# Mixer rescheduling: earlier attention slots, later V transposes, short-convolution taps computed after the h projection, group norms moved into the output projection

A Trainium2 kernel in Tile, reviewed for correctness before it was run.

## The reference

~~~python
import jax, jax.numpy as jnp
from jax import lax
import numpy as np
D_MODEL = 1024
BATCH = 1
SEQ = 512
DEPTH = 2
N_META = 16
MIX_WIDTH = D_MODEL
ATTN_WIDTH = MIX_WIDTH // 2
CONV_WIDTH = MIX_WIDTH - ATTN_WIDTH
HEAD_DIM = 64
N_Q_HEADS = ATTN_WIDTH // HEAD_DIM
N_KV_HEADS = 2
GROUP = N_Q_HEADS // N_KV_HEADS
KV_WIDTH = N_KV_HEADS * HEAD_DIM
CONV_GROUPS = 8
CONV_K = 3
WINDOW = 128
BLOCK = 128
LEAD_PAD = BLOCK - N_META
ROPE_THETA = 500000.0
ROT_DIM = HEAD_DIM // 4
D_FF = 4 * D_MODEL
IN_WIDTH = ATTN_WIDTH + 2 * KV_WIDTH + 3 * CONV_WIDTH
EPS = 1e-6
kernel_name = 'hymba_swa_sink_shortconv_sandwich'
def rmsnorm(x, g):
    x32 = x.astype(jnp.float32)
    y = x32 * lax.rsqrt(jnp.mean(x32 * x32, axis=-1, keepdims=True) + EPS)
    return y.astype(x.dtype) * g.astype(x.dtype)
def rope_tables(n_pos):
    pos = jnp.arange(n_pos, dtype=jnp.float32)
    inv_freq = jnp.power(jnp.float32(ROPE_THETA), -jnp.arange(0, ROT_DIM, 2, dtype=jnp.float32) / ROT_DIM)
    ang = pos[:, None] * inv_freq[None, :]
    return jnp.cos(ang), jnp.sin(ang)
def partial_rope(t, cos, sin):
    half = ROT_DIM // 2
    t32 = t[..., :ROT_DIM].astype(jnp.float32)
    t1, t2 = t32[..., :half], t32[..., half:]
    c, s = cos[None, :, None, :], sin[None, :, None, :]
    rot = jnp.concatenate([t1 * c - t2 * s, t2 * c + t1 * s], axis=-1).astype(t.dtype)
    return jnp.concatenate([rot, t[..., ROT_DIM:]], axis=-1)
def sliding_window_gqa_sinks(q, k, v, sink):
    bsz, L = q.shape[0], q.shape[1]
    pad = ((0, 0), (LEAD_PAD, 0), (0, 0), (0, 0))
    q, k, v = jnp.pad(q, pad), jnp.pad(k, pad), jnp.pad(v, pad)
    Lp = L + LEAD_PAD
    nb = Lp // BLOCK
    qb = q.reshape(bsz, nb, BLOCK, N_KV_HEADS, GROUP, HEAD_DIM)
    def band(t):
        tb = t.reshape(bsz, nb, BLOCK, N_KV_HEADS, HEAD_DIM)
        prev = jnp.pad(tb, ((0, 0), (1, 0), (0, 0), (0, 0), (0, 0)))[:, :-1]
        return jnp.concatenate([prev, tb], axis=2)
    kw, vw = band(k), band(v)
    s = jnp.einsum('bnqhgd,bnkhd->bnhgqk', qb, kw,
                   preferred_element_type=jnp.float32) * (HEAD_DIM ** -0.5)
    blk = jnp.arange(nb)[:, None, None]
    qpos = blk * BLOCK + jnp.arange(BLOCK)[None, :, None]
    kpos = (blk - 1) * BLOCK + jnp.arange(2 * BLOCK)[None, None, :]
    mask = (kpos <= qpos) & (qpos - kpos < WINDOW) & (kpos >= LEAD_PAD)
    s = jnp.where(mask[None, :, None, None], s, -jnp.inf)
    sk = sink.astype(jnp.float32).reshape(1, 1, N_KV_HEADS, GROUP, 1, 1)
    m = jnp.maximum(jnp.max(s, axis=-1, keepdims=True), sk)
    e = jnp.exp(s - m)
    p = e / (jnp.sum(e, axis=-1, keepdims=True) + jnp.exp(sk - m))
    o = jnp.einsum('bnhgqk,bnkhd->bnqhgd', p.astype(v.dtype), vw)
    return o.reshape(bsz, Lp, N_Q_HEADS * HEAD_DIM)[:, LEAD_PAD:]
def short_gated_conv(b_gate, c_gate, h, w):
    u = c_gate * h
    y = lax.conv_general_dilated(u, w[:, None, :].astype(u.dtype), window_strides=(1,),
                                 padding=[(CONV_K - 1, 0)],
                                 dimension_numbers=('NWC', 'WIO', 'NWC'),
                                 feature_group_count=CONV_WIDTH)
    return b_gate * y
def setup_inputs(seed: int = 0) -> dict:
    key = jax.random.key(seed)
    ks = jax.random.split(key, 16)
    f32 = jnp.float32
    def nrm(k, shape, scale):
        return jax.random.normal(k, shape, f32) * scale
    def gain(k, shape):
        return 1.0 + 0.05 * jax.random.normal(k, shape, f32)
    return {
        'x': nrm(ks[0], (BATCH, SEQ, D_MODEL), 1.0),
        'meta_tokens': nrm(ks[1], (N_META, D_MODEL), 1.0),
        'mix_pre_g': gain(ks[2], (DEPTH, D_MODEL)),
        'w_in': nrm(ks[3], (DEPTH, D_MODEL, IN_WIDTH), D_MODEL ** -0.5),
        'conv_w': nrm(ks[4], (DEPTH, CONV_K, CONV_WIDTH), CONV_K ** -0.5),
        'sinks': nrm(ks[5], (DEPTH, N_Q_HEADS), 0.5),
        'attn_out_g': gain(ks[6], (DEPTH, ATTN_WIDTH)),
        'conv_out_g': gain(ks[7], (DEPTH, CONV_WIDTH)),
        'w_out': nrm(ks[8], (DEPTH, MIX_WIDTH, D_MODEL), MIX_WIDTH ** -0.5),
        'mix_post_g': gain(ks[9], (DEPTH, D_MODEL)),
        'mlp_pre_g': gain(ks[10], (DEPTH, D_MODEL)),
        'w_up': nrm(ks[11], (DEPTH, D_MODEL, D_FF), D_MODEL ** -0.5),
        'w_down': nrm(ks[12], (DEPTH, D_FF, D_MODEL), D_FF ** -0.5),
        'mlp_post_g': gain(ks[13], (DEPTH, D_MODEL)),
    }
def reference(x, meta_tokens, mix_pre_g, w_in, conv_w, sinks, attn_out_g, conv_out_g,
              w_out, mix_post_g, mlp_pre_g, w_up, w_down, mlp_post_g):
    bsz = x.shape[0]
    meta = jnp.broadcast_to(meta_tokens[None].astype(x.dtype), (bsz, N_META, D_MODEL))
    h = jnp.concatenate([meta, x], axis=1)
    L = h.shape[1]
    cos, sin = rope_tables(L)
    s_q = ATTN_WIDTH
    s_k = s_q + KV_WIDTH
    s_v = s_k + KV_WIDTH
    s_b = s_v + CONV_WIDTH
    s_c = s_b + CONV_WIDTH
    for l in range(DEPTH):
        a = rmsnorm(h, mix_pre_g[l])
        proj = a @ w_in[l]
        q = proj[..., :s_q].reshape(bsz, L, N_Q_HEADS, HEAD_DIM)
        k = proj[..., s_q:s_k].reshape(bsz, L, N_KV_HEADS, HEAD_DIM)
        v = proj[..., s_k:s_v].reshape(bsz, L, N_KV_HEADS, HEAD_DIM)
        b_gate = proj[..., s_v:s_b]
        c_gate = proj[..., s_b:s_c]
        hc = proj[..., s_c:]
        q = partial_rope(q, cos, sin)
        k = partial_rope(k, cos, sin)
        y_attn = sliding_window_gqa_sinks(q, k, v, sinks[l])
        y_conv = short_gated_conv(b_gate, c_gate, hc, conv_w[l])
        y = jnp.concatenate([rmsnorm(y_attn, attn_out_g[l]),
                             rmsnorm(y_conv, conv_out_g[l])], axis=-1)
        h = h + rmsnorm(y @ w_out[l], mix_post_g[l])
        a = rmsnorm(h, mlp_pre_g[l])
        f = jnp.square(jax.nn.relu(a @ w_up[l])) @ w_down[l]
        h = h + rmsnorm(f, mlp_post_g[l])
    return h[:, N_META:]
_drawn_inputs = setup_inputs
def setup_inputs(seed=0):
    import zlib
    import numpy as np
    out = dict(_drawn_inputs(seed))
    spreads = {}
    factors = {'sinks': 8.0}
    for name, (base, spread) in spreads.items():
        noise = np.random.default_rng([zlib.crc32(name.encode()), seed]).standard_normal(out[name].shape)
        drawn = base * np.exp(spread * noise) if base else spread * noise
        out[name] = __import__('jax').numpy.asarray(drawn.astype(out[name].dtype))
    for name, factor in factors.items():
        out[name] = (out[name] * factor).astype(out[name].dtype)
    return out
~~~

## The kernel before

This version passed the check below.

~~~python
from contextlib import ExitStack
import numpy as np
import concourse.bass as bass
from concourse import mybir
from concourse._compat import with_exitstack
F32 = mybir.dt.float32
F32R = mybir.dt.float32r
AF = mybir.ActivationFunctionType
ALU = mybir.AluOpType
P = 128
D = 1024
KT = D // P
NM = 16
L = 528
LP = 640
PAD = 112
NCH = 4
CAP, PCAP = 7, 5
NA = 5
SCORES_AT = 7
PERIODS = (2, 3, 2, 3, 2, 2, 2, 2)
EPS = 1e-6
NEG = -1.0e30
RA = (0, 272)
RB = (272, 528)
XA = (16, 272)
G_PRE, G_ATT, G_CONV, G_POST, G_MPRE, G_MPOST, G_CW, G_N = 0, 8, 12, 16, 24, 32, 40, 52
@with_exitstack
def trunk_kernel(ctx, tc, xT, gains, sinkb, sinkm, rope, masks, maskm, ident_in, w_in, w_out, w_up, w_down, outT):
    nc = tc.nc
    ACT, DVE, POOL, PE = nc.scalar, nc.vector, nc.gpsimd, nc.tensor
    ACT.preload_act_table_set("natural_log_exp_and_others")
    cp = ctx.enter_context(tc.tile_pool(name="cp", bufs=1))
    wp = ctx.enter_context(tc.tile_pool(name="wp", bufs=1))
    tp = ctx.enter_context(tc.tile_pool(name="tp", bufs=1))
    pp = ctx.enter_context(tc.tile_pool(name="pp", bufs=8, space=bass.MemoryType.PSUM))
    def bank():
        return pp.tile([P, 512], F32, tag="ps", name="ps")
    def tmp(w=272):
        return tp.tile([P, 272], F32, tag="t", name="t", bufs=8)[:, :w]
    h = cp.tile([P, KT, L], F32, name="h")
    z = cp.tile([P, KT, L], F32, name="z")
    a_hi = cp.tile([P, KT, L], F32R, name="a_hi")
    a_lo = cp.tile([P, KT, L], F32R, name="a_lo")
    f_hi = cp.tile([P, KT, L], F32R, name="f_hi")
    f_lo = cp.tile([P, KT, L], F32R, name="f_lo")
    k_hi = cp.tile([P, 2, LP], F32R, name="k_hi")
    k_lo = cp.tile([P, 2, LP], F32R, name="k_lo")
    vv = cp.tile([P, 5, 2, P], F32R, name="vv")
    gt = cp.tile([P, 2, G_N], F32, name="gt")
    sb = cp.tile([P, 2, 8], F32, name="sb")
    sm = cp.tile([64, 2, 2], F32, name="sm")
    rt = cp.tile([P, L], F32, name="rt")
    ct, st, r2, sws = z[:, 4, :], z[:, 5, :], z[:, 7, :], (z[:, 6, :], z[:, 3, :], z[:, 2, :])
    qm = cp.tile([P, 2, 64], F32R, name="qm")
    mk = cp.tile([P, 256], F32, name="mk")
    mkm = cp.tile([64, NM], F32, name="mkm")
    tx = cp.tile([P, 3, 4, L // 2], F32R, name="tx")
    ident = cp.tile([P, P], F32, name="ident")
    ones = cp.tile([P, 2, P], F32, name="ones")
    epst = cp.tile([P, 4], F32, name="epst")
    blocks = []
    for l in range(2):
        blocks += [("in", l, 512), ("in", l, 640)]
        blocks += [("in", l, P * j) for j in range(4)]
        for jp in range(2):
            for base in (1280, 1792, 768):
                blocks += [("in", l, base + 256 * jp + 128 * m) for m in range(2)]
        blocks += [("out", l, m) for m in range(8)]
        for c in range(NCH):
            if c:
                blocks += [("upx", l, (8 * c + 2 * m, n)) for m in range(4) for n in range(7)]
            else:
                blocks += [("up", l, 8 * c + m) for m in range(8)]
            blocks += [("down", l, (c, m)) for m in range(8)]
    size = lambda i: 1 if blocks[i][0] == "upx" else 2
    prepared = []
    last_load = []
    used = [0]
    done = [0]
    taken = [0]
    cap = [CAP]
    def half():
        return wp.tile([P, 4, P], F32, tag="wraw", name="wraw", bufs=5)
    def cast(raw, hi, lo):
        ACT.activation(hi, raw, AF.Copy)
        DVE.tensor_tensor(lo, raw, hi.bitcast(F32), ALU.subtract)
    pair = {}
    def prep_pair(l, m, n):
        if n == 0:
            for name, k, mm in (("A11", 0, m), ("A21", 0, m + 1), ("A22", 4, m + 1), ("A12", 4, m)):
                pair[name] = half()
                nc.sync.dma_start(pair[name], w_up[l].rearrange("(k p) m -> p k m", p=P)[:, k:k + 4, P * mm:P * mm + P])
        flat = lambda t: t.rearrange("p k m -> p (k m)")
        f = wp.tile([P, KT, P], F32R, tag="w", name="wf", bufs=2 * CAP)
        if n == 1:
            pair["S1"], pair["S2"] = (utile()[:, :512].rearrange("p (k m) -> p k m", k=4) for _ in range(2))
            DVE.tensor_tensor(pair["S1"], pair["A21"], pair["A22"], ALU.add)
            DVE.tensor_tensor(pair["S2"], pair["A11"], pair["S1"], ALU.subtract)
        if n == 2:
            pair["S3"] = pair["A21"]
            DVE.tensor_tensor(pair["S3"], pair["A21"], pair["A11"], ALU.subtract)
        if n == 6:
            pair["S4"] = pair["S2"]
            DVE.tensor_tensor(pair["S4"], pair["A12"], pair["S2"], ALU.add)
        cast(pair[("A11", "S2", "S3", "S1", "A12", "A22", "S4")[n]], f[:, 0:4, :], f[:, 4:8, :])
        prepared.append((f[:, 0:4, :], f[:, 4:8, :]))
    def prep(beside=None):
        if len(prepared) == len(blocks):
            return
        taken[0] += size(len(prepared))
        kind, l, sub = blocks[len(prepared)]
        if kind == "upx":
            return prep_pair(l, *sub)
        hi = wp.tile([P, KT, P], F32R, tag="w", name="whi", bufs=2 * CAP)
        lo = wp.tile([P, KT, P], F32R, tag="w", name="wlo", bufs=2 * CAP)
        raws = []
        for i in range(2):
            raw = half()
            raws.append(raw)
            ks = slice(4 * i, 4 * i + 4)
            dma = nc.sync.dma_start
            if kind == "out":
                col = slice(P * sub, P * sub + P)
                if i == 0:
                    for g in range(2):
                        dma(raw[g * 64:(g + 1) * 64], w_out[l, g * 256:(g + 1) * 256, col].rearrange("(j p) m -> p j m", p=64))
                else:
                    dma(raw, w_out[l, 512:1024, col].rearrange("(k p) m -> p k m", p=P))
            elif kind == "down":
                c, m = sub
                dma(raw, w_down[l, c * 1024:(c + 1) * 1024, P * m:P * m + P].rearrange("(k p) m -> p k m", p=P)[:, ks, :])
            else:
                src, off = (w_in, sub) if kind == "in" else (w_up, P * sub)
                last_load[:] = [dma(raw, src[l].rearrange("(k p) m -> p k m", p=P)[:, ks, off:off + P])]
            if beside:
                beside[2 * i]()
                cast(raw, hi[:, ks, :], lo[:, ks, :])
                beside[2 * i + 1]()
        if not beside:
            for i in range(2):
                ks = slice(4 * i, 4 * i + 4)
                cast(raws[i], hi[:, ks, :], lo[:, ks, :])
        prepared.append((hi, lo))
    def wtile():
        used[0] += 1
        return used[0] - 1
    def wtiles(n):
        return [wtile() for _ in range(n)]
    def refill(most=9):
        while len(prepared) < len(blocks) and taken[0] + size(len(prepared)) <= 2 * cap[0] and most:
            prep()
            most -= 1
    def tile_done(most=9):
        taken[0] -= size(done[0])
        done[0] += 1
        refill(most)
    def mm3(ps, whi, wlo, ahi, alo, first, last, onto=False):
        PE.matmul(ps, whi, ahi, start=first, stop=False, skip_group_check=onto)
        PE.matmul(ps, whi, alo, start=False, stop=False, skip_group_check=onto)
        PE.matmul(ps, wlo, ahi, start=False, stop=last, skip_group_check=onto)
    def mm2(ps, a, b, first, last):
        for n in range(2):
            PE.matmul(ps, a[n], b[n], start=first and n == 0, stop=last and n == 1)
    def mms(items, act, hooks={}):
        banks = [bank() for _ in items]
        items = [(prepared[w], r, ev) for w, r, ev in items]
        for k in range(KT):
            ahi, alo = act(k)
            for (w, (t0, t1), _), ps in zip(items, banks):
                mm3(ps[:, :t1 - t0], w[0][:, k, :], w[1][:, k, :], ahi[:, t0:t1], alo[:, t0:t1], k == 0, k == KT - 1)
            if k in hooks:
                hooks[k]()
        return [lambda ev=ev, ps=ps, n=t1 - t0: ev(ps[:, :n]) for (_, (t0, t1), ev), ps in zip(items, banks)]
    def gemm(item, act):
        for ev in mms([item], act):
            ev()
    def act_a(k):
        return a_hi[:, k, :], a_lo[:, k, :]
    def act_f(k):
        return f_hi[:, k, :], f_lo[:, k, :]
    def act_y(k):
        s = k + 4 if k < 4 else k - 4
        return f_hi[:, s, :], f_lo[:, s, :]
    def meansq(acc, which, more=None):
        n = acc.shape[1]
        ps = bank()[:, :n]
        PE.matmul(ps, ones[:, which, :], acc, start=True, stop=more is None)
        if more is not None:
            PE.matmul(ps, ones[:, which, :], more, start=False, stop=True)
        return ps
    def chain(w, out, eps=EPS):
        n = out.shape[1]
        ln, y0, t1 = tmp(n), tmp(n), tmp(n)
        i = 0 if eps else 3
        ACT.activation(ln, w, AF.Ln, scale=-2.0, bias=epst[:, i:i + 1])
        ACT.activation(y0, ln, AF.Exp, scale=-0.5)
        ACT.activation(t1, y0, AF.Square)
        DVE.scalar_tensor_tensor(t1, w, -0.5 * eps, t1, ALU.add, ALU.mult)
        DVE.scalar_tensor_tensor(out, t1, 1.5, y0, ALU.add, ALU.mult)
    def utile():
        return tp.tile([P, L + 2], F32, tag="u", name="u", bufs=2)
    def stile(n):
        return tp.tile([P, 272], F32, tag="s", name="s", bufs=2)[:, :n]
    pend = []
    def flush():
        while pend:
            pend.pop(0)()
    accs = {}
    held = set()
    last_sq = []
    def new_acc(name):
        accs[name] = tp.tile([P, L], F32, tag="acc", name="acc", bufs=2)
        held.discard(name)
    def add_sq(name, first, src, r, eng=None):
        t0, t1 = r
        acc = accs[name][:, t0:t1]
        if first and name not in held:
            ACT.activation(acc, src, AF.Square)
        else:
            sq = tmp(t1 - t0) if t1 - t0 <= 272 else utile()[:, :t1 - t0]
            ACT.activation(sq, src, AF.Square)
            return (eng or DVE).tensor_tensor(acc, acc, sq, ALU.add)
    def split(hi, lo, src):
        ACT.activation(hi, src, AF.Copy)
        DVE.tensor_tensor(lo, src, hi.bitcast(F32), ALU.subtract)
    def hold(name):
        new_acc(name)
        held.add(name)
    def pre_rstd(r, name):
        t0, t1 = r
        w = meansq(accs["h"][:, t0:t1], 0)
        if name not in held:
            hold(name)
        acc = accs[name][:, t0:t1]
        if name == "c":
            chain(w, rt[:, t0:t1])
            ACT.activation(acc, w, AF.Identity, scale=-8 * EPS, bias=epst[:, 2:3])
        else:
            ACT.activation(acc, w, AF.Square, scale=-2 * (8 * EPS) ** 0.5, bias=epst[:, 1:2])
    class Post:
        def __init__(self, l, col, r, nxt):
            self.l, self.col, self.r, self.nxt = l, col, r, nxt
            self.late = None
        def start(self):
            t0, t1 = self.r
            self.s = stile(t1 - t0)
            chain(meansq(accs["z"][:, t0:t1], 0, last_sq.pop() if last_sq else None), self.s, EPS if self.col == G_POST else 0.0)
            held.discard("z")
        def step(self, k):
            t0, t1 = self.r
            hk = h[:, k, t0:t1]
            t = tmp(t1 - t0)
            c = self.col + k
            if self.col == G_POST or self.nxt is None:
                self.dve = DVE.tensor_tensor(t, z[:, k, t0:t1], self.s, ALU.mult)
            else:
                self.dve = DVE.scalar_tensor_tensor(t, z[:, k, t0:t1], gt[:, self.l, c:c + 1], self.s, ALU.mult, ALU.mult)
            DVE.tensor_tensor(hk, hk, t, ALU.add)
            if self.nxt is None:
                self.store(nc.sync, k)
                return
            l2, c2 = self.nxt
            g = gt[:, l2, c2 + k:c2 + k + 1]
            self.act = ACT.activation(a_hi[:, k, t0:t1], hk, AF.Copy, scale=g)
            add_sq("h", k == 0, hk, self.r)
            self.flush()
            def late():
                DVE.scalar_tensor_tensor(a_lo[:, k, t0:t1], hk, g, a_hi[:, k, t0:t1].bitcast(F32), ALU.mult, ALU.subtract)
            self.late = late
        def store(self, queue, k):
            t0, t1 = self.r
            queue.dma_start(outT.rearrange("(k p) t -> p k t", p=P)[:, k, t0 - NM:t1 - NM], h[:, k, t0:t1])
        def finish(self):
            t0, t1 = self.r
            n = t1 - t0
            self.start()
            both = self.s.unsqueeze(1).to_broadcast([P, 2, n])
            for k in range(0, KT, 2):
                t = utile()[:, :2 * n].rearrange("p (k t) -> p k t", k=2)
                hk = h[:, k:k + 2, t0:t1]
                DVE.tensor_tensor(t, z[:, k:k + 2, t0:t1], both, ALU.mult)
                DVE.tensor_tensor(hk, hk, t, ALU.add)
                (nc.sync, nc.scalar)[k // 2 % 2].dma_start(
                    outT.rearrange("(k p) t -> p k t", p=P)[:, k:k + 2, t0 - NM:t1 - NM], hk)
        def flush(self):
            if self.late:
                self.late()
            self.late = None
        def steps(self, i):
            self.step(2 * i)
            self.step(2 * i + 1)
            if i == 3:
                self.flush()
    class Start(Post):
        def start(self):
            pass
        def step(self, k):
            t0, t1 = self.r
            hk = h[:, k, t0:t1]
            g = gt[:, 0, G_PRE + k:G_PRE + k + 1]
            self.act = ACT.activation(a_hi[:, k, t0:t1], hk, AF.Copy, scale=g)
            self.flush()
            def late():
                DVE.scalar_tensor_tensor(a_lo[:, k, t0:t1], hk, g, a_hi[:, k, t0:t1].bitcast(F32), ALU.mult, ALU.subtract)
            self.late = late
        pool = None
        def load(self, i):
            t0, t1 = self.r
            nc.sync.dma_start(h[:, 2 * i:2 * i + 2, t0:t1], xT.rearrange("(k p) t -> p k t", p=P)[:, 2 * i:2 * i + 2, t0:t1])
        def sums(self, i):
            for k in (2 * i, 2 * i + 1):
                s = add_sq("h", k == 0, h[:, k, self.r[0]:self.r[1]], self.r)
                self.pool = s if k == 3 else self.pool
        def steps(self, i):
            super().steps(i)
            if self.r == RB:
                self.sums(i)
    ACT.dma_start(gt, gains)
    POOL.memset(ones[:, 0, :], -0.5 / 1024)
    warm = bank()
    for n in range(10):
        PE.matmul(warm[:, :P], ones[:, 0, :], ones[:, 0, :], start=True, stop=True)
    POOL.memset(ones[:, 1, :], -0.5 / 512)
    for i, c in enumerate((EPS, EPS * (8 * EPS) ** 0.5, 4 * EPS * EPS, 0.0)):
        POOL.memset(epst[:, i:i + 1], c)
    new_acc("h")
    def first_tiles(act, pB, rA, rB, nxt):
        items, tables, after, pcap, norm = nxt
        w = wtiles(NA)
        iA, iB = items(w, 0), items(w, 1)
        evs = []
        def rstd_a():
            pre_rstd(rA, norm)
            tables(0)
        initial = isinstance(pB, Start)
        at = (2, 4) if initial else (3, 5)
        groups = [(i,) for i in range(NA)] if initial else [(0, 1, 2), (3,), (4,)]
        steps = iter(range(4))
        for group in groups:
            i = group[0]
            hooks = {}
            if i == 0:
                hooks = {1 if initial else 4: pB.start}
            if i == at[0]:
                hooks = {at[1]: rstd_a}
            if not initial:
                evs += mms([iA[j] for j in group], act, hooks)
            elif i == 0:
                evs += mms(iA[:2], act)
            elif i >= 2:
                evs += mms([iA[i]], act, hooks)
            ready = [evs] if initial else [evs[:3]] if i == at[0] else [[ev] for ev in evs]
            if i >= at[0]:
                for run in ready:
                    waiting = pend[:]
                    pend.clear()
                    for ev in run:
                        ev()
                    for f in waiting:
                        f()
                evs = [] if initial else evs[3:] if i == at[0] else []
            for n in (0, 1)[:1 if len(group) == 1 else 2]:
                m = next(steps, None)
                if m is not None:
                    pB.steps(m)
            after(group[-1])
        cap[0] = pcap
        evs = mms(iB[:3], act)
        pre_rstd(rB, norm)
        tables(1)
        flush()
        for ev in evs:
            ev()
            tile_done()
        for i in range(3, NA):
            waiting = pend[:]
            pend.clear()
            gemm(iB[i], act)
            for f in waiting:
                f()
            tile_done()
    def boundary(l, w, act, col, post, nxt):
        rA, rB = xrange(l)
        pA, pB = post(rA), post(rB)
        add = col == G_MPOST
        col = (l, col)
        n = len(w)
        for i in range(n):
            ev, = mms([(w[i], rB, z_evac(8 - n + i, rB, add, True, col))], act, {7: pA.start} if i == 0 else {})
            ev()
            if 0 < i < 5:
                pA.steps(i - 1)
            if 0 < i < 5 and nxt:
                with tc.issue_after(pA.dve.ins), tc.issue_after(pA.act.ins):
                    tile_done(1)
            else:
                tile_done(1)
        if nxt is None:
            pB.finish()
            return
        first_tiles(act_a, pB, rA if post(rA).nxt[0] == l else RA, rB, nxt)
    def xrange(l):
        return (RA if l == 0 else XA, RB)
    def z_evac(m, r, add, final, col):
        t0, t1 = r
        l, c = col
        g = gt[:, l, c + m:c + m + 1]
        def ev(ps):
            zz = z[:, m, t0:t1]
            if add:
                DVE.tensor_tensor(zz, zz, ps, ALU.add)
                if final and l == 1 and m == 7 and r == RB:
                    sq = tmp(t1 - t0)
                    ACT.activation(sq, zz, AF.Square)
                    last_sq.append(sq)
                elif final:
                    add_sq("z", m == 0, zz, r)
                if final:
                    if l == 1:
                        ACT.activation(zz, zz, AF.Copy, scale=g)
            elif final:
                ACT.activation(zz, ps, AF.Copy, scale=g)
                add_sq("z", m == 0, ps, r)
            else:
                ACT.activation(zz, ps, AF.Copy)
        return ev
    class Mixer:
        def __init__(self, l):
            self.l = l
            self.xr = xrange(l)
            self.v_later = []
            self.nsw = {}
        def tables(self, n):
            t0, t1 = (RA, RB)[n]
            nc.sync.dma_start(ct[:, t0:t1], rope[0][:, t0:t1])
            nc.sync.dma_start(st[:, t0:t1], rope[1][:, t0:t1])
            ACT.activation(r2[:, t0:t1], rt[:, t0:t1], AF.Square)
            DVE.tensor_tensor(ct[:, t0:t1], ct[:, t0:t1], rt[:, t0:t1], ALU.mult)
            DVE.tensor_tensor(st[:, t0:t1], st[:, t0:t1], rt[:, t0:t1], ALU.mult)
            for sw in sws:
                POOL.memset(sw[:, t0:t1], 0.0)
        def rope_evac(self, parts, r, meta=None):
            t0, t1 = r
            def ev(ps):
                n = t1 - t0
                raw = tmp(n)
                ACT.activation(raw, ps, AF.Copy)
                n2 = self.nsw.setdefault(t1, 0)
                sw = sws[n2 % 3][:, t0:t1]
                self.nsw[t1] += 1
                for b in (0, 64):
                    nc.sync.dma_start(sw[b:b + 8, :], raw[b + 8:b + 16, :])
                    nc.sync.dma_start(sw[b + 8:b + 16, :], raw[b:b + 8, :])
                def rest():
                    u = tmp(n)
                    DVE.tensor_tensor(u, sw, st[:, t0:t1], ALU.mult)
                    DVE.tensor_tensor(raw, raw, ct[:, t0:t1], ALU.mult)
                    DVE.tensor_tensor(raw, raw, u, ALU.add)
                    parts(raw)
                    if meta is not None:
                        c = 2 * (meta % 2) * NM
                        self.q_parts([qm[:, meta // 2, c + n * NM:c + n * NM + NM] for n in range(2)], raw[:, 0:NM])
                pend.append(rest)
            return ev
        def v_evac(self, n):
            t0, t1 = (RA, RB)[n]
            def ev(ps):
                vT = utile()
                pad = PAD if n == 0 else 0
                if pad:
                    POOL.memset(vT[:, :pad], 0.0)
                DVE.tensor_tensor(vT[:, pad:pad + t1 - t0], ps, rt[:, t0:t1], ALU.mult)
                b0, nb = (0, 3) if n == 0 else (3, 2)
                def later():
                    bk = bank()
                    for b in range(nb):
                        PE.transpose(bk[:, b * P:(b + 1) * P], vT[:, b * P:(b + 1) * P], ident)
                    split(vv[:, b0:b0 + nb, :, 0:64], vv[:, b0:b0 + nb, :, 64:P],
                          bk[:, :nb * P].rearrange("p (b g c) -> p b g c", b=nb, g=2))
                self.v_later.append(later)
            return ev
        def k_evac(self, n):
            t0, t1 = (RA, RB)[n]
            cols = slice(PAD + t0, PAD + t1)
            def parts(raw):
                for half in (0, 1):
                    for g in range(2):
                        src = slice(64 * g, 64 * g + 64)
                        dst = src if half == 0 else slice(64 - 64 * g, P - 64 * g)
                        ACT.activation(k_hi[dst, g, cols], raw[src], AF.Copy)
                for half in (0, 1):
                    for g in range(2):
                        src = slice(64 * g, 64 * g + 64)
                        dst = src if half == 0 else slice(64 - 64 * g, P - 64 * g)
                        DVE.tensor_tensor(k_lo[dst, g, cols], raw[src], k_hi[src, g, cols].bitcast(F32), ALU.subtract)
            return self.rope_evac(parts, (t0, t1))
        def q_parts(self, q, raw):
            for g in range(2):
                src = slice(64 * g, 64 * g + 64)
                ACT.activation(q[g][src], raw[src], AF.Copy)
            for g in range(2):
                src, dst = slice(64 * g, 64 * g + 64), slice(64 - 64 * g, P - 64 * g)
                DVE.tensor_tensor(q[g][dst], raw[src], q[g][src].bitcast(F32), ALU.subtract)
        def q_evac(self, j, n):
            t0, t1 = self.xr[n]
            q = [f[:, j, t0:t1] for f in (f_hi, f_lo)]
            return self.rope_evac(lambda raw: self.q_parts(q, raw), (t0, t1), j if t0 == 0 else None)
        def items(self, w, n):
            r = (RA, RB)[n]
            return [(w[0], r, self.k_evac(n)), (w[1], r, self.v_evac(n)),
                    ] + [(w[2 + j], self.xr[n], self.q_evac(j, n)) for j in range(NA - 2)]
        def after(self, i):
            if i == NA - 1:
                self.v_later[0]()
    def mixer(l, mx, mlp_first):
        xr = xrange(l)
        cr = (RA if l == 0 else (NM - 2, RA[1]), RB)
        new_acc("a")
        yat = z
        def softmax(S, nh, sink, rows, keys, mxt):
            ng = tp.tile([P, 4], F32, tag="ng", name="ng", bufs=3)[:rows, :nh]
            dn = tp.tile([P, 4], F32, tag="dn", name="dn", bufs=3)[:rows, :nh]
            se = tp.tile([P, 4], F32, tag="se", name="se", bufs=3)[:rows, :nh]
            DVE.tensor_tensor(mxt, mxt, sink, ALU.max)
            DVE.tensor_scalar(ng, mxt, -1.0, None, ALU.mult)
            DVE.tensor_tensor(se, sink, mxt, ALU.subtract)
            ACT.activation(se, se, AF.Exp)
            for i in range(nh):
                ACT.activation(S[:, i, keys], S[:, i, keys], AF.Exp, bias=ng[:, i:i + 1], accum_out=dn[:, i:i + 1])
            def rest():
                DVE.tensor_tensor(dn, dn, se, ALU.add)
                DVE.reciprocal(dn, dn)
                for i in range(nh):
                    DVE.tensor_scalar(S[:, i, keys], S[:, i, keys], dn[:, i:i + 1], None, ALU.mult)
            pend.append(rest)
        def masked(out, ps, mask, mxt):
            DVE.tensor_tensor_reduce(out=out, in0=ps, in1=mask, scale=0.125, scalar=NEG, op0=ALU.add, op1=ALU.max,
                                     accum_out=mxt)
        sbufs, pbufs = {}, {}
        def scores(i, g):
            S = wp.tile([P, 4, 256], F32, tag="w", name="S", bufs=2 * CAP)
            mxt = tp.tile([P, 4], F32, tag="mx", name="mx", bufs=3)
            q0 = NM + 128 * i
            ks = slice(128 * i, 128 * i + 256)
            keys = slice(PAD if i == 0 else 0, 256)
            if i == 0:
                POOL.memset(S[:, :, :PAD], 0.0)
            for jp in range(2):
                bk = bank()
                for jj in range(2):
                    j = 2 * jp + jj
                    sc = bk[:, jj * 256:(jj + 1) * 256]
                    q = (f_hi, f_lo)[j % 2][:, 2 * g + j // 2, q0:q0 + 128]
                    mm2(sc, (q, q), (k_hi[:, g, ks], k_lo[:, g, ks]), True, True)
                for jj in range(2):
                    j = 2 * jp + jj
                    masked(S[:, j, keys], bk[:, jj * 256:(jj + 1) * 256][:, keys], mk[:, keys], mxt[:, j:j + 1])
            softmax(S, 4, sb[:, l, 4 * g:4 * g + 4], P, keys, mxt)
            sbufs[(i, g)] = S
        def pT():
            return wp.tile([P, 2, 512], F32R, tag="w", name="p", bufs=2 * CAP)
        def transp(i, g):
            S = sbufs.pop((i, g))
            pbufs[(i, g)] = []
            for kb in range(2):
                bk = bank()
                for j in range(4):
                    PE.transpose(bk[:, j * P:(j + 1) * P], S[:, j, kb * P:(kb + 1) * P], ident)
                p = pT()
                split(p[:, 0, :], p[:, 1, :], bk)
                pbufs[(i, g)].append((p[:, 0, :], p[:, 1, :]))
        def attend(i, g):
            ybk = bank()
            for kb, (phi, plo) in enumerate(pbufs.pop((i, g))):
                mm2(ybk, (vv[:, i + kb, g, :],) * 2, (phi, plo), kb == 0, kb == 1)
            q0 = NM + 128 * i
            rows = slice(g * 64, (g + 1) * 64)
            y = pT()[:64, 0].bitcast(F32)
            ACT.activation(y, ybk[64:P], AF.Copy)
            DVE.tensor_tensor(yat[rows, 0:4, q0:q0 + 128], ybk[:64].rearrange("p (j q) -> p j q", j=4),
                              y.rearrange("p (j q) -> p j q", j=4), ALU.add)
        def meta_scores():
            S = stile(256)[:64].rearrange("p (a b) -> p a b", a=2)
            mxt = tp.tile([P, 4], F32, tag="mx", name="mx", bufs=3)[:64, :2]
            keys = slice(PAD, P)
            POOL.memset(S[:, :, :PAD], 0.0)
            for g in range(2):
                bk = bank()
                mm2(bk[:64, 0:P], (qm[:, g, :],) * 2, (k_hi[:, g, 0:P], k_lo[:, g, 0:P]), True, True)
                masked(S[:, g, keys], bk[:64, keys], mkm, mxt[:, g:g + 1])
            softmax(S, 2, sm[:, l, :], 64, keys, mxt)
            sbufs["m"] = S
        def meta_transp():
            S = sbufs.pop("m")
            bk = bank()
            for g in range(2):
                PE.transpose(bk[:, g * 64:(g + 1) * 64], S[:, g, :], ident[:64, :64])
            p = pT()
            split(p[:, 0, :P], p[:, 1, :P], bk[:, :P])
            pbufs["m"] = (p[:, 0, :P], p[:, 1, :P])
        def meta_attend():
            ps = pbufs.pop("m")
            ybk = bank()
            y = pT()[:64, 0, :P].bitcast(F32)
            for g in range(2):
                mm2(ybk[:, g * 64:(g + 1) * 64], (vv[:, 0, g, :],) * 2, [p[:, g * 64:(g + 1) * 64] for p in ps], True, True)
            ACT.activation(y, ybk[64:P, :P], AF.Copy)
            for g in range(2):
                cols = slice(g * 64, (g + 1) * 64)
                DVE.tensor_tensor(yat[cols, 0:4, 0:NM], ybk[:64, cols].rearrange("p (j q) -> p j q", j=4),
                                  y[:, cols].rearrange("p (j q) -> p j q", j=4), ALU.add)
        us = {}
        def c_evac(j, r):
            t0, t1 = r
            def ev(ps):
                if j not in us:
                    us[j] = utile()
                    POOL.memset(us[j][:, 0:2], 0.0)
                DVE.tensor_tensor(us[j][:, 2 + t0:2 + t1], ps, r2[:, t0:t1], ALU.mult)
            return ev
        def h_evac(j, r):
            t0, t1 = r
            def ev(ps):
                u = us[j][:, 2 + t0:2 + t1]
                DVE.tensor_tensor(u, u, ps, ALU.mult)
            return ev
        def b_evac(j, r):
            t0, t1 = r
            def ev(ps):
                n = t1 - t0
                w = [gt[:, l, G_CW + 4 * x + j:G_CW + 4 * x + j + 1] for x in range(3)]
                u = us[j]
                t = tmp(n)
                ACT.activation(t, u[:, 2 + t0:2 + t1], AF.Copy, scale=w[2])
                for x in (1, 0):
                    t2 = tmp(n)
                    ACT.activation(t2, u[:, x + t0:x + t1], AF.Copy, scale=w[x])
                    DVE.tensor_tensor(t, t, t2, ALU.add)
                y = z[:, 4 + j, t0:t1]
                DVE.tensor_tensor(y, t, ps, ALU.mult)
                add_sq("c", j == 0, y, r)
            return ev
        def group_norm(src, dst, name, col, r):
            t0, t1 = r
            box = []
            def factor():
                box.append(stile(t1 - t0))
                chain(meansq(accs[name][:, t0:t1], 1), box[0], 0.0 if name == "c" else EPS)
            def out(j):
                y = tmp(t1 - t0)
                DVE.scalar_tensor_tensor(y, z[:, src + j, t0:t1], gt[:, l, col + j:col + j + 1], box[0], ALU.mult, ALU.mult)
                hi, lo = f_hi[:, dst + j, t0:t1], f_lo[:, dst + j, t0:t1]
                ACT.activation(hi, y, AF.Copy)
                box[1:] = [lambda: DVE.tensor_tensor(lo, y, hi.bitcast(F32), ALU.subtract)]
            def step(j):
                late = box[1:]
                if j < 4:
                    out(j)
                for f in late:
                    f()
            return [factor] + [lambda j=j: step(j) for j in range(5)]
        def attn_sums(r):
            t0, t1 = r
            for j in range(4):
                add_sq("a", j == 0, yat[:, j, t0:t1], r)
        def attn_norm(n):
            return group_norm(0, 4, "a", G_ATT, xr[n])
        def conv_norm(n):
            return group_norm(4, 0, "c", G_CONV, xr[n])
        def at_once(steps):
            return lambda: [f() for f in steps]
        plan = [("q", j, n) for j in range(NA - 2, 4) for n in range(2)]
        for jp in range(2):
            for kind in "chb":
                t = [(kind, 2 * jp + m, n) for m in range(2) for n in range(2)]
                if kind == "b" and jp == 1:
                    t = [t[0], t[2], t[1], t[3]]
                plan += t
        between = {}
        def put(i, *fs):
            between.setdefault(i, []).extend(fs)
        order = [(i, g) for i in range(4) for g in range(2)]
        S = [lambda i=i, g=g: scores(i, g) for i, g in order]
        T = [lambda i=i, g=g: transp(i, g) for i, g in order]
        A = [lambda i=i, g=g: attend(i, g) for i, g in order]
        put(1, mx.v_later[1])
        at = SCORES_AT
        put(at, S[0])
        put(at + 1, S[1])
        if l == 0:
            put(at + 2, meta_scores)
            put(at + 5, meta_transp)
            put(at + 6, meta_attend)
        pos = at + 3
        for n in range(8):
            put(pos, T[n])
            put(pos + 1, A[n])
            if n == 3:
                put(pos + 1, lambda: attn_sums(xr[0]))
                put(pos + 3, *attn_norm(0))
            if n == 7:
                put(pos + 1, lambda: attn_sums(RB))
            if n + 2 < 8:
                put(pos + 1, S[n + 2])
            pos += PERIODS[n]
        put(len(plan) - 2, *conv_norm(0))
        tiles = {}
        for i, (kind, j, n) in enumerate(plan):
            if (kind, j) not in tiles:
                tiles[(kind, j)] = wtile()
            r = (xr if kind in "qb" else cr)[n]
            ev = {"q": lambda: mx.q_evac(j, n), "c": lambda: c_evac(j, r), "h": lambda: h_evac(j, r),
                  "b": lambda: b_evac(j, r)}[kind]()
            waiting = pend[:]
            pend.clear()
            gemm((tiles[(kind, j)], r, ev), act_a)
            for f in waiting:
                f()
            if n == 1:
                tile_done()
            for f in between.pop(i, []):
                f()
        for i in sorted(between):
            for f in between[i]:
                f()
        flush()
        held.discard("c")
        new_acc("z")
        new_acc("h")
        cap[0] = CAP
        refill()
        w = wtiles(6)
        evs = mms([(w[m], xr[0], z_evac(m, xr[0], False, True, (l, G_POST))) for m in range(4)], act_y,
                  {1: at_once(attn_norm(1)), 3: at_once(conv_norm(1))})
        for ev in evs:
            ev()
        for m in range(4, 6):
            gemm((w[m], xr[0], z_evac(m, xr[0], False, True, (l, G_POST))), act_y)
        for m in range(2):
            gemm((w[m], xr[1], z_evac(m, xr[1], False, True, (l, G_POST))), act_y)
            tile_done()
        for m in range(6, 8):
            w.append(wtile())
            gemm((w[m], xr[0], z_evac(m, xr[0], False, True, (l, G_POST))), act_y)
        boundary(l, w[2:], act_y, G_POST, lambda r: Post(l, G_POST, r, (l, G_MPRE)), mlp_first)
    def f_evac(m, r):
        t0, t1 = r
        def ev(ps):
            f = tmp(t1 - t0) if t1 - t0 <= 272 else utile()[:, :t1 - t0]
            DVE.tensor_scalar(f, ps, 0.0, None, ALU.max)
            ACT.activation(f, f, AF.Square)
            split(f_hi[:, m, t0:t1], f_lo[:, m, t0:t1], f)
        return ev
    def fast(l):
        n = L // 2 if l == 0 else 256
        c0 = xrange(l)[0][0]
        N0, N1 = slice(c0, c0 + n), slice(c0 + n, c0 + 2 * n)
        view = lambda t: t.rearrange("p a b -> p (a b)")[:, :4 * n].rearrange("p (k t) -> p k t", k=4)
        tv = [view(k_hi), view(k_lo), view(vv.rearrange("p a b c -> p a (b c)"))] + [tx[:, i, :, :n] for i in range(3)]
        T = {"T1": (a_hi[:, 0:4, N1], a_lo[:, 0:4, N1]), "T2": tv[0:2], "T3": tv[2:4], "T4": tv[4:6]}
        for name, ks, N in (("B11", slice(0, 4), N0), ("B21", slice(4, 8), N0), ("B22", slice(4, 8), N1)):
            T[name] = (a_hi[:, ks, N], a_lo[:, ks, N])
        return N0, N1, T
    def fast_sums(l, k):
        N0, N1, T = fast(l)
        n = N0.stop - N0.start
        g1, g2 = (gt[:, l, G_MPRE + i:G_MPRE + i + 1] for i in (k, k + 4))
        d, x, t2, t3, t4 = (tmp(n) for _ in range(5))
        parts = lambda name: [t[:, k, :] for t in T[name]]
        DVE.tensor_tensor(d, h[:, k, N1], h[:, k, N0], ALU.subtract)
        ACT.activation(x, h[:, k + 4, N1], AF.Copy, scale=g2)
        hi, lo = parts("T1")
        ACT.activation(hi, d, AF.Copy, scale=g1)
        DVE.scalar_tensor_tensor(t2, d, g1, x, ALU.mult, ALU.subtract)
        DVE.scalar_tensor_tensor(lo, d, g1, hi.bitcast(F32), ALU.mult, ALU.subtract)
        DVE.scalar_tensor_tensor(t3, h[:, k, N1], g1, x, ALU.mult, ALU.subtract)
        split(*parts("T2"), t2)
        DVE.scalar_tensor_tensor(t4, h[:, k + 4, N0], g2, t2, ALU.mult, ALU.add)
        split(*parts("T3"), t3)
        split(*parts("T4"), t4)
    def fast_pair(l, m):
        N0, N1, T = fast(l)
        n = N0.stop - N0.start
        b1, b6, b7, b5 = (bank()[:, :n] for _ in range(4))
        def product(ps, name, onto=False):
            whi, wlo = prepared[wtile()]
            hi, lo = T[name]
            for k in range(4):
                mm3(ps, whi[:, k, :], wlo[:, k, :], hi[:, k, :], lo[:, k, :], not onto and k == 0, k == 3, onto)
            tile_done()
        def plus(a, ps):
            t = tmp(n)
            DVE.tensor_tensor(t, a, ps, ALU.add)
            return t
        def out(x, m, N):
            ACT.activation(x, x, AF.Relu)
            ACT.activation(x, x, AF.Square)
            split(f_hi[:, m, N], f_lo[:, m, N], x)
        product(b1, "B11")
        p1 = tmp(n)
        ACT.activation(p1, b1, AF.Copy)
        product(b6, "T2")
        u2 = plus(p1, b6)
        product(b7, "T3")
        u3 = plus(u2, b7)
        product(b5, "T1")
        out(plus(u3, b5), m + 1, N1)
        product(b1, "B21", True)
        x = tmp(n)
        DVE.tensor_scalar(x, b1, 0.0, None, ALU.max)
        ACT.activation(x, x, AF.Square)
        split(f_hi[:, m, N0], f_lo[:, m, N0], x)
        product(b7, "T4", True)
        out(plus(u2, b7), m + 1, N0)
        product(b5, "B22", True)
        out(plus(u2, b5), m, N1)
    def mlp_items(l):
        xr = xrange(l)
        return (lambda w, n: [(w[m], xr[n], f_evac(m, xr[n])) for m in range(NA)]), (lambda n: None), (lambda i: None), CAP, "z"
    def mlp(l, nxt, first):
        xr = xrange(l)
        full = xr if l == 0 else [(xr[0][0], xr[1][1])]
        def one(evac, act):
            w = wtile()
            for r in full:
                gemm((w, r, evac(r)), act)
            tile_done()
        for c in range(NCH):
            if c == 0:
                for m in range(NA, 8):
                    one(lambda r: f_evac(m, r), act_a)
            else:
                for m in range(0, 8, 2):
                    fast_pair(l, m)
            last = c == NCH - 1
            if last:
                new_acc("h")
            for m in range(2 if last else 8):
                one(lambda r: z_evac(m, r, c > 0, last, (l, G_MPOST)), act_f)
                if c == 0 and m < 4:
                    fast_sums(l, m)
        if nxt is not None:
            clear_pad()
        w = wtiles(6)
        for m in range(6):
            gemm((w[m], xr[0], z_evac(2 + m, xr[0], True, True, (l, G_MPOST))), act_f)
        boundary(l, w, act_f, G_MPOST, lambda r: Post(l, G_MPOST, r, nxt), first)
    def clear_pad():
        for t in (k_hi, k_lo):
            POOL.memset(t[:, :, :PAD].bitcast(F32), 0.0)
    m0, m1 = Mixer(0), Mixer(1)
    first = [(m.items, m.tables, m.after, PCAP, "c") for m in (m0, m1)]
    sA, sB = Start(0, 0, RA, (0, 0)), Start(0, 0, RB, (0, 0))
    prep((lambda: sA.load(0), lambda: sA.steps(0), lambda: sA.load(1), lambda: sA.steps(1)))
    prep((lambda: sA.load(2), lambda: sA.steps(2), lambda: sA.load(3), lambda: sA.steps(3)))
    for i in range(4):
        prep()
        with tc.issue_after(last_load[0].ins):
            sB.load(i)
        sA.sums(i)
    refill()
    with tc.issue_after(sA.pool.ins):
        POOL.dma_start(ident, ident_in)
        POOL.dma_start(sb, sinkb)
        POOL.dma_start(sm, sinkm)
        POOL.dma_start(mk, masks)
        POOL.dma_start(mkm, maskm)
    clear_pad()
    first_tiles(act_a, sB, RA, RB, first[0])
    mixer(0, m0, mlp_items(0))
    mlp(0, (1, G_PRE), first[1])
    mixer(1, m1, mlp_items(1))
    mlp(1, None, None)
def _rope_tables():
    pos = np.arange(L, dtype=np.float32)
    inv = np.power(np.float32(500000.0), -np.arange(0, 16, 2, dtype=np.float32) / np.float32(16))
    ang = (pos[None, :] * inv[:, None]).astype(np.float32)
    c, s = np.cos(ang).astype(np.float32), np.sin(ang).astype(np.float32)
    t = np.zeros((2, P, L), np.float32)
    t[0] = 1.0
    for b in (0, 64):
        t[0, b:b + 8], t[0, b + 8:b + 16] = c, c
        t[1, b:b + 8], t[1, b + 8:b + 16] = -s, s
    return t
def _masks():
    i = np.arange(P)[:, None]
    j = np.arange(256)[None, :]
    m = np.where((j <= i + P) & (j > i), 0.0, NEG).astype(np.float32)
    t = (np.arange(64) % NM)[:, None]
    mm = np.where(np.arange(NM)[None, :] <= t, 0.0, NEG).astype(np.float32)
    return m, mm
def _columns(v):
    return v.reshape(v.shape[0], -1, P).transpose(2, 0, 1)
def kernel(**inputs):
    import concourse.bacc as _bacc
    import concourse.tile as _tile
    from concourse.bass_utils import run_bass_kernel_spmd as _run
    a = {k: np.asarray(v) for k, v in inputs.items()}
    xT = np.ascontiguousarray(np.concatenate([a["meta_tokens"], a["x"][0]], axis=0).T)
    att = a["attn_out_g"].reshape(2, 2, 4, 64).transpose(1, 3, 0, 2).reshape(P, 2, 4)
    cw = a["conv_w"].reshape(2, 3, 4, P).transpose(3, 0, 1, 2).reshape(P, 2, 12)
    gains = np.ascontiguousarray(np.concatenate(
        [_columns(a["mix_pre_g"]), att, _columns(a["conv_out_g"]), _columns(a["mix_post_g"]),
         _columns(a["mlp_pre_g"]), _columns(a["mlp_post_g"]), cw], axis=2))
    sinkb = np.ascontiguousarray(np.broadcast_to(a["sinks"][None], (P, 2, 8)))
    sinkm = np.ascontiguousarray(np.repeat(a["sinks"].reshape(2, 2, 4).transpose(2, 0, 1), NM, axis=0))
    masks, maskm = _masks()
    arrays = {
        "xT": xT, "gains": gains, "sinkb": sinkb, "sinkm": sinkm, "rope": _rope_tables(), "masks": masks,
        "maskm": maskm, "ident": np.eye(P, dtype=np.float32),
        "w_in": np.ascontiguousarray(a["w_in"]), "w_out": np.ascontiguousarray(a["w_out"]),
        "w_up": np.ascontiguousarray(a["w_up"]), "w_down": np.ascontiguousarray(a["w_down"]),
    }
    nc = _bacc.Bacc("TRN2", target_bir_lowering=False, num_devices=1, dynamic_dma_scratch_size=1024)
    args = [nc.dram_tensor(f"in_{n}", v.shape, mybir.dt.from_np(v.dtype), kind="ExternalInput").ap()
            for n, v in arrays.items()]
    args.append(nc.dram_tensor("outT", (D, 512), F32, kind="ExternalOutput").ap())
    with _tile.TileContext(nc, schedule_with_timeline_sim=True) as tc:
        trunk_kernel(tc, *args)
    r = _run(nc, [{f"in_{n}": v for n, v in arrays.items()}], core_ids=[0])
    return np.ascontiguousarray(r.results[0]["outT"].T)[None]
~~~

## The change

The change fills the mixer's projection loop more evenly. Attention scores start at plan step 4 instead of 7, and the V transposes of the first token range move out of `first_tiles` into the plan. The three convolution taps are computed as deferred work after the `h` projection and accumulated directly in `z[:, 4 + j]`, so the `b` evacuation is one multiply and a square. The conv norm of the first token range moves into the first `w_out` matmul group, where the matmuls on the attention half cover it.

~~~diff
--- before.py
+++ after.py
@@ -16,10 +16,10 @@
 PAD = 112
 NCH = 4
 CAP, PCAP = 7, 5
 NA = 5
-SCORES_AT = 7
-PERIODS = (2, 3, 2, 3, 2, 2, 2, 2)
+SCORES_AT = 4
+PERIODS = (2, 2, 3, 2, 2, 3, 2, 2)
 EPS = 1e-6
 NEG = -1.0e30
 RA = (0, 272)
 RB = (272, 528)
@@ -325,9 +325,9 @@
     for i, c in enumerate((EPS, EPS * (8 * EPS) ** 0.5, 4 * EPS * EPS, 0.0)):
         POOL.memset(epst[:, i:i + 1], c)
     new_acc("h")
     def first_tiles(act, pB, rA, rB, nxt):
-        items, tables, after, pcap, norm = nxt
+        items, tables, pcap, norm = nxt
         w = wtiles(NA)
         iA, iB = items(w, 0), items(w, 1)
         evs = []
         def rstd_a():
@@ -363,9 +363,8 @@
             for n in (0, 1)[:1 if len(group) == 1 else 2]:
                 m = next(steps, None)
                 if m is not None:
                     pB.steps(m)
-            after(group[-1])
         cap[0] = pcap
         evs = mms(iB[:3], act)
         pre_rstd(rB, norm)
         tables(1)
@@ -509,11 +508,8 @@
         def items(self, w, n):
             r = (RA, RB)[n]
             return [(w[0], r, self.k_evac(n)), (w[1], r, self.v_evac(n)),
                     ] + [(w[2 + j], self.xr[n], self.q_evac(j, n)) for j in range(NA - 2)]
-        def after(self, i):
-            if i == NA - 1:
-                self.v_later[0]()
     def mixer(l, mx, mlp_first):
         xr = xrange(l)
         cr = (RA if l == 0 else (NM - 2, RA[1]), RB)
         new_acc("a")
@@ -621,25 +617,23 @@
             return ev
         def h_evac(j, r):
             t0, t1 = r
             def ev(ps):
-                u = us[j][:, 2 + t0:2 + t1]
-                DVE.tensor_tensor(u, u, ps, ALU.mult)
+                u = us[j]
+                DVE.tensor_tensor(u[:, 2 + t0:2 + t1], u[:, 2 + t0:2 + t1], ps, ALU.mult)
+                def taps():
+                    w = [gt[:, l, G_CW + 4 * x + j:G_CW + 4 * x + j + 1] for x in range(3)]
+                    y = z[:, 4 + j, t0:t1]
+                    ACT.activation(y, u[:, 2 + t0:2 + t1], AF.Copy, scale=w[2])
+                    for x in (1, 0):
+                        DVE.scalar_tensor_tensor(y, u[:, x + t0:x + t1], w[x], y, ALU.mult, ALU.add)
+                pend.append(taps)
             return ev
         def b_evac(j, r):
             t0, t1 = r
             def ev(ps):
-                n = t1 - t0
-                w = [gt[:, l, G_CW + 4 * x + j:G_CW + 4 * x + j + 1] for x in range(3)]
-                u = us[j]
-                t = tmp(n)
-                ACT.activation(t, u[:, 2 + t0:2 + t1], AF.Copy, scale=w[2])
-                for x in (1, 0):
-                    t2 = tmp(n)
-                    ACT.activation(t2, u[:, x + t0:x + t1], AF.Copy, scale=w[x])
-                    DVE.tensor_tensor(t, t, t2, ALU.add)
                 y = z[:, 4 + j, t0:t1]
-                DVE.tensor_tensor(y, t, ps, ALU.mult)
+                DVE.tensor_tensor(y, y, ps, ALU.mult)
                 add_sq("c", j == 0, y, r)
             return ev
         def group_norm(src, dst, name, col, r):
             t0, t1 = r
@@ -683,9 +677,10 @@
         order = [(i, g) for i in range(4) for g in range(2)]
         S = [lambda i=i, g=g: scores(i, g) for i, g in order]
         T = [lambda i=i, g=g: transp(i, g) for i, g in order]
         A = [lambda i=i, g=g: attend(i, g) for i, g in order]
-        put(1, mx.v_later[1])
+        put(0, mx.v_later[0])
+        put(2, mx.v_later[1])
         at = SCORES_AT
         put(at, S[0])
         put(at + 1, S[1])
         if l == 0:
@@ -697,15 +692,14 @@
             put(pos, T[n])
             put(pos + 1, A[n])
             if n == 3:
                 put(pos + 1, lambda: attn_sums(xr[0]))
-                put(pos + 3, *attn_norm(0))
+                put(pos + 4, *attn_norm(0))
             if n == 7:
                 put(pos + 1, lambda: attn_sums(RB))
             if n + 2 < 8:
                 put(pos + 1, S[n + 2])
             pos += PERIODS[n]
-        put(len(plan) - 2, *conv_norm(0))
         tiles = {}
         for i, (kind, j, n) in enumerate(plan):
             if (kind, j) not in tiles:
                 tiles[(kind, j)] = wtile()
@@ -731,9 +725,9 @@
         cap[0] = CAP
         refill()
         w = wtiles(6)
         evs = mms([(w[m], xr[0], z_evac(m, xr[0], False, True, (l, G_POST))) for m in range(4)], act_y,
-                  {1: at_once(attn_norm(1)), 3: at_once(conv_norm(1))})
+                  {0: at_once(conv_norm(0)), 4: at_once(attn_norm(1)), 6: at_once(conv_norm(1))})
         for ev in evs:
             ev()
         for m in range(4, 6):
             gemm((w[m], xr[0], z_evac(m, xr[0], False, True, (l, G_POST))), act_y)
@@ -816,9 +810,9 @@
         product(b5, "B22", True)
         out(plus(u2, b5), m, N1)
     def mlp_items(l):
         xr = xrange(l)
-        return (lambda w, n: [(w[m], xr[n], f_evac(m, xr[n])) for m in range(NA)]), (lambda n: None), (lambda i: None), CAP, "z"
+        return (lambda w, n: [(w[m], xr[n], f_evac(m, xr[n])) for m in range(NA)]), (lambda n: None), CAP, "z"
     def mlp(l, nxt, first):
         xr = xrange(l)
         full = xr if l == 0 else [(xr[0][0], xr[1][1])]
         def one(evac, act):
@@ -849,9 +843,9 @@
     def clear_pad():
         for t in (k_hi, k_lo):
             POOL.memset(t[:, :, :PAD].bitcast(F32), 0.0)
     m0, m1 = Mixer(0), Mixer(1)
-    first = [(m.items, m.tables, m.after, PCAP, "c") for m in (m0, m1)]
+    first = [(m.items, m.tables, PCAP, "c") for m in (m0, m1)]
     sA, sB = Start(0, 0, RA, (0, 0)), Start(0, 0, RB, (0, 0))
     prep((lambda: sA.load(0), lambda: sA.steps(0), lambda: sA.load(1), lambda: sA.steps(1)))
     prep((lambda: sA.load(2), lambda: sA.steps(2), lambda: sA.load(3), lambda: sA.steps(3)))
     for i in range(4):
~~~

## The check

The check is the build for the chip, then a run in the instruction-level simulator with its race detector on. The run must end, and the outputs must be finite and agree with the reference within bounds. The ways it can end:

A. it passes
B. a data race: two accesses to the same memory (SBUF, PSUM or DRAM) that nothing orders, a PSUM bank conflict among them
C. a semaphore race: a wait that different increments can meet, or an increment or clear that is not ordered with a wait and can change what the wait sees
D. deadlock or hang: instructions wait on each other for ever, whether the build finds the cycle, the simulator stops, or the run times out
E. NaN or inf turns up in an output or on the way
F. wrong values: finite, but they differ from the reference by more than the check allows
G. a read of memory that was never written or still holds another tile's data, or an access out of bounds
H. the build refuses the kernel: no space, an operand or instruction that the hardware rules do not allow, or a check of the builder such as low-precision accumulation
I. the chip stops the program with an error

## The review, before the run

**Plan order.** The plan has 26 steps: q3 at 0–1, c0/c1 at 2–5, h0/h1 at 6–9, b0/b1 at 10–13, c2/c3 at 14–17, h2/h3 at 18–21, b2/b3 at 22–25. Deferred work in `pend` runs after the next gemm.

**Tag "w" (14 slots, 10 for weights under `PCAP`).**
- Scores fall at 4, 5, 8, 10, 12, 15, 17, 19. Transposes fall at 7, 9, 11, 14, 16, 18, 21, 23, and each attend one step later.
- Each softmax `rest` runs one gemm after its scores, always before its transpose.
- The peak is two S tiles and two p tiles. At step 9 `meta_transp` adds a p tile, but T1's second p is first written after S1's last transpose, so four slots suffice, as before.

**Tag "u" (2 slots).** vT0 and vT1 are both live through `first_tiles`, where no other `utile` is written. `put(0, mx.v_later[0])` frees vT0 before `us[0]` is first written at step 2. `put(2, mx.v_later[1])` frees vT1 before `us[1]` at step 4. `us[2]` at 14 follows the last tap of `us[0]`, after gemm 8. There is no slot cycle.

**z aliases.** Taps overwrite `ct` (z 4), `st` (z 5), `sws[0]` (z 6) and `r2` (z 7). The last rope work runs after gemm 2, and the last `r2` read is c3 at step 17. Taps for j=3 start after gemm 21. This is safe.

**Taps before b.** The tightest case is h(3,0) at 20, with taps after gemm 21 and b(3,0) at 23. This is safe.

**Norm hooks.** `act_y` takes the attention slots for k<4 and the conv slots from k=4. `conv_norm(0)` in hook 0 is therefore written before its first reader. Hooks 4 and 6 write only `xr[1]`, read later. The "acc" tiles a and c are last read in the hooks, before z_evac first writes the z accumulator. PSUM needs four banks plus one for `meansq`, out of eight.

**Operands.** The new `scalar_tensor_tensor` has both tensor inputs starting at partition 0, and writes in place over the same elements. This is legal.

**Tap range, the least trusted place.** The taps used to run in `b_evac`, whose range is `xr`. They now run in `h_evac`, whose range is `cr`, by `r = (xr if kind in "qb" else cr)[n]`.

In layer 0, `cr` is `(RA, RB)`. The reads start at columns 0, 1 and 2, and columns 0–1 are cleared by `POOL.memset(us[j][:, 0:2], 0.0)`. This is fine.

In layer 1, `cr = (RA if l == 0 else (NM - 2, RA[1]), RB)` gives (14, 272):
- `c_evac` writes `us[j][:, 2 + t0:2 + t1]`, which is columns 16–273. The second range writes 274–529. With the memset, columns 2–15 of the tile are never written.
- The old `b_evac` used t0=16, so its lowest tap read column 16. The two tokens before 16 in `cr` existed to supply that halo.
- The new taps use t0=14. For x=2 they read 16–273, which is written.
- For x=1, `u[:, x + t0:x + t1]` is 15–272, and column 15 is unwritten.
- For x=0 it is 14–271, and columns 14 and 15 are unwritten.

The "u" slots have been used many times by then. In layer 1 `us[0]` takes the slot of vT0, which wrote columns 14 and 15, so those bytes still belong to an earlier tile. The simulator refuses such a read. The first one is the x=1 tap of j=0, deferred from step 6 and run after gemm 7 of layer 1.

The damage to values would be nil: only z columns 14 and 15 are polluted, and `b_evac` and everything after it reads from 16. A comparison of outputs alone would not notice; the memory check does. Nothing in layer 0 or at build appears to fail sooner.

A 2%, B 1%, C 0.5%, D 3%, E 2%, F 1%, G 89%, H 1%, I 0.5%.

Forecast: G.

## The result

The version read memory that it had not written, or went out of bounds.

~~~text
RuntimeError: Attempt to read data for sbuf tensor u_8169 (id: 915) accessed memory that's potentially conflicting with
  - u_7706 (line 202, id: 867)
~~~

## The repair

A later version passed the same check. Against the failing version:

~~~diff
--- before.py
+++ after.py
@@ -622,10 +622,11 @@
                 DVE.tensor_tensor(u[:, 2 + t0:2 + t1], u[:, 2 + t0:2 + t1], ps, ALU.mult)
                 def taps():
                     w = [gt[:, l, G_CW + 4 * x + j:G_CW + 4 * x + j + 1] for x in range(3)]
-                    y = z[:, 4 + j, t0:t1]
-                    ACT.activation(y, u[:, 2 + t0:2 + t1], AF.Copy, scale=w[2])
+                    first = max(t0, xr[0][0])
+                    y = z[:, 4 + j, first:t1]
+                    ACT.activation(y, u[:, 2 + first:2 + t1], AF.Copy, scale=w[2])
                     for x in (1, 0):
-                        DVE.scalar_tensor_tensor(y, u[:, x + t0:x + t1], w[x], y, ALU.mult, ALU.add)
+                        DVE.scalar_tensor_tensor(y, u[:, x + first:x + t1], w[x], y, ALU.mult, ALU.add)
                 pend.append(taps)
             return ev
         def b_evac(j, r):
~~~

## Why

**The fault.** The change moved the three convolution taps out of `b_evac` and into the deferred `taps` of `h_evac`. The tap expressions kept the same form, but `t0` now means something else. The plan loop picks the range with `r = (xr if kind in "qb" else cr)[n]`, so `b` gets `xr` and `h` gets `cr`.

In layer 0 both first ranges start at 0. In layer 1, `xr[0]` is `XA`, which is (16, 272). There `cr = (RA if l == 0 else (NM - 2, RA[1]), RB)` gives (14, 272). The two extra tokens are the halo that a three-tap causal filter needs in front of token 16.

**The arithmetic, layer 1, first range.**
- Token t is stored at column t + 2. `c_evac` writes `us[j][:, 2 + t0:2 + t1]`, the slice 16:274, and `h_evac` multiplies the same slice in place.
- `POOL.memset(us[j][:, 0:2], 0.0)` writes columns 0 and 1. Nothing writes columns 2 to 15.
- In the passing version the lowest tap read, with t0 = 16, was `u[:, 0 + 16:...]`, which starts at column 16.
- In the failing version t0 = 14. The x=2 read is 16:274, all written. The x=1 read is 15:273 and takes column 15 unwritten. The x=0 read is 14:272 and takes columns 14 and 15 unwritten.

**How the message comes about.** Tiles from `utile()` share tag "u" with `bufs=2`, so in layer 1 each `us[j]` sits in a slot that an earlier `u` tile used. Columns 14 and 15 still belong to that tile. This fits the message, which names two `u` tiles: the reader `u_8169` and the earlier `u_7706`.

In code order the first such read is the x=1 tap of j=0. It is queued by the `h` evacuation at plan step 6 and issued after the gemm of step 7. Layer 0 has no gap, because columns 0 and 1 are cleared and the rest is written from column 2.

**The repair.** `first = max(t0, xr[0][0])` is 16 for the first range of layer 1. For the second range it is 272, and in layer 0 it changes nothing. The tap reads become 18:274, 17:273 and 16:272, all inside the written slice.

The line that removes the refused read is the `scalar_tensor_tensor` line with `x + first`. The `y` and `ACT.activation` lines change with it so that the three operands keep one shape. The ACT read itself was legal before.

This cures the fault. The halo is now an input only, and no convolution output is computed for tokens 14 and 15, which nothing uses.

The repair touches nothing else. The new `SCORES_AT` and `PERIODS`, the moved V transposes, the moved norm hooks and the accumulation in `z` all stand in the version that passed. They have nothing to do with the failure.

**Not settled.** The message does not say which j, which tap or which layer. It also does not say whether `u_7706` is a V tile or an earlier convolution tile. The layer follows from the arithmetic; the rest is code order.

## On a chip

By the code, the outputs would not suffer. The stale columns reach only columns 14 and 15 of `z[:, 4 + j]`, while `b_evac`, `add_sq` and the group norm read layer 1 from column 16 on, so only the checker objects. This rests on the code alone; no chip run is shown.

## The review in hindsight

The review forecast G and named the cause. The deciding step was to ask which range the moved lines now receive: "The taps used to run in `b_evac`, whose range is `xr`. They now run in `h_evac`, whose range is `cr`". It then put numbers on layer 1 and compared the written slice with each tap's read.

It also separated the outcome from the values, seeing that the polluted columns are never consumed. That rules out F and leaves the memory check as the one that objects.

One statement agrees with the code order, but the message does not confirm it: "`us[0]` takes the slot of vT0". The message names only a `u` tile, and the conclusion does not need the particular one, since any earlier tile covering columns 14 and 15 gives the same refusal.

## What to carry to other kernels

When code moves from one callback to another, work out again every variable it captures, ranges above all: the same expression over `t0:t1` can cover a halo that was meant only as input. For a shifted-window read, compare the lowest and highest column read with those written, for every layer or trip whose range differs. A first layer that starts at 0 with cleared padding can hide the gap. A result that nobody uses can still stop the simulator if it is computed from bytes that its own tile never wrote.
